# Chunk-by-chunk hand-off of the FFN inner activations between VectorE, ScalarE and TensorE

A Trainium2 kernel in raw Bass, reviewed for correctness before it was run.

## The reference

~~~python
import math
import jax, jax.numpy as jnp
from jax import lax
import numpy as np
D_MODEL = 1024
BATCH = 1
SEQ = 1024
DEPTH = 1
DEC_BATCH = 8
DEC_SEQ = 8
PAST_LEN = 4096
PAGE_SIZE = 128
A_HEADS = 6
A_HEAD_DIM = 64
A_WIDTH = A_HEADS * A_HEAD_DIM
DECAY_LORA = 64
ICLR_LORA = 64
GATE_LORA = 128
A_COLS = 3 * A_WIDTH + DECAY_LORA + ICLR_LORA + GATE_LORA
B_HEADS = 6
B_NOPE_DIM = 64
B_ROPE_DIM = 32
B_V_DIM = 64
B_WIDTH = B_HEADS * B_V_DIM
KV_RANK = 256
ROPE_BASE = 10000.0
B_COLS = B_HEADS * (B_NOPE_DIM + B_ROPE_DIM) + KV_RANK + B_ROPE_DIM
Q_BLOCK = 128
C_GROUPS = 4
C_GROUP_DIM = 64
C_WIDTH = C_GROUPS * C_GROUP_DIM
POOL_WINDOWS = (2, 4, 8, 16)
POOL_PREFIX = 15
IN_COLS = A_COLS + B_COLS + C_WIDTH
D_FF = 2816
CONV_WIDTH = 3
NORM_EPS = 1e-6
GN_EPS = A_HEAD_DIM * 1e-5
kernel_name = 'hymba_rwkv7_mla_pool_convglu_step'
def rmsnorm(x, g):
    xf = x.astype(jnp.float32)
    y = xf * lax.rsqrt(jnp.mean(xf * xf, axis=-1, keepdims=True) + NORM_EPS)
    return (y * g.astype(jnp.float32)).astype(x.dtype)
def rope_tables(pos):
    inv = ROPE_BASE ** (-jnp.arange(0, B_ROPE_DIM, 2, dtype=jnp.float32) / B_ROPE_DIM)
    ang = pos.astype(jnp.float32)[:, None] * inv[None, :]
    return jnp.cos(ang), jnp.sin(ang)
def apply_rope(x, cos, sin):
    xf = x.astype(jnp.float32)
    h = xf.shape[-1] // 2
    x1, x2 = xf[..., :h], xf[..., h:]
    return jnp.concatenate([x1 * cos - x2 * sin, x1 * sin + x2 * cos], axis=-1).astype(x.dtype)
def rwkv7_mix(pa, shift_prev, wkv_prev, p):
    Bn, T, _ = pa.shape
    prev = jnp.concatenate([shift_prev[:, None].astype(pa.dtype), pa[:, :-1]], axis=1)
    s = (pa + (prev - pa) * p['mu_shift']).astype(jnp.float32)
    o1, o2, o3 = A_WIDTH, 2 * A_WIDTH, 3 * A_WIDTH
    o4 = o3 + DECAY_LORA
    o5 = o4 + ICLR_LORA
    r, k, v = s[..., :o1], s[..., o1:o2], s[..., o2:o3]
    wd, ad, gd = s[..., o3:o4], s[..., o4:o5], s[..., o5:]
    w_log = -jax.nn.softplus(-(p['decay_w0'] + jnp.tanh(wd) @ p['decay_w2'])) - 0.5
    decay = jnp.exp(-jnp.exp(w_log))
    a = jax.nn.sigmoid(p['iclr_a0'] + ad @ p['iclr_a2'])
    g = jax.nn.sigmoid(gd) @ p['gate_g2']
    hd = lambda t: t.reshape(Bn, T, A_HEADS, A_HEAD_DIM)
    kk = hd(k * p['k_k'])
    kk = kk * lax.rsqrt(jnp.maximum(jnp.sum(kk * kk, axis=-1, keepdims=True), 1e-24))
    k = k * (1.0 + (a - 1.0) * p['k_a'])
    rh, kh, vh, wh, ah = hd(r), hd(k), hd(v), hd(decay), hd(a)
    xs = tuple(jnp.moveaxis(t, 1, 0) for t in (rh, wh, kh, vh, -kk, kk * ah))
    def step(S, inp):
        r_t, w_t, k_t, v_t, a_t, b_t = inp
        sa = jnp.einsum('bhij,bhj->bhi', S, a_t)
        S = S * w_t[:, :, None, :] + sa[..., None] * b_t[:, :, None, :] + v_t[..., None] * k_t[:, :, None, :]
        return S, jnp.einsum('bhij,bhj->bhi', S, r_t)
    S_T, ys = lax.scan(step, wkv_prev.astype(jnp.float32), xs)
    y = jnp.moveaxis(ys, 0, 1)
    mu = jnp.mean(y, axis=-1, keepdims=True)
    var = jnp.mean(jnp.square(y - mu), axis=-1, keepdims=True)
    y = ((y - mu) * lax.rsqrt(var + GN_EPS)).reshape(Bn, T, A_WIDTH) * p['lnx_w'] + p['lnx_b']
    bonus = (jnp.sum(rh * kh * p['r_k'], axis=-1, keepdims=True) * vh).reshape(Bn, T, A_WIDTH)
    out = (y + bonus) * g
    return out.astype(pa.dtype), pa[:, -1], S_T
def mla_mix(pb, pos, past, p):
    Bn, T, _ = pb.shape
    qn_end = B_HEADS * B_NOPE_DIM
    qr_end = qn_end + B_HEADS * B_ROPE_DIM
    c_end = qr_end + KV_RANK
    q_nope = pb[..., :qn_end].reshape(Bn, T, B_HEADS, B_NOPE_DIM)
    q_rope = pb[..., qn_end:qr_end].reshape(Bn, T, B_HEADS, B_ROPE_DIM)
    ckv = rmsnorm(pb[..., qr_end:c_end], p['kv_norm_g'])
    cos, sin = rope_tables(pos)
    q_rope = apply_rope(q_rope, cos[:, None], sin[:, None])
    kr = apply_rope(pb[..., c_end:], cos, sin)
    q_lat = jnp.einsum('bthd,chd->bthc', q_nope, p['w_uk'])
    scale = (B_NOPE_DIM + B_ROPE_DIM) ** -0.5
    f32 = jnp.float32
    if past is None:
        nb = T // Q_BLOCK
        blocks = lambda t: jnp.moveaxis(t.reshape((Bn, nb, Q_BLOCK) + t.shape[2:]), 1, 0)
        def attend(blk):
            ql, qr, qp = blk
            sc = (jnp.einsum('bqhc,bkc->bhqk', ql, ckv, preferred_element_type=f32)
                  + jnp.einsum('bqhr,bkr->bhqk', qr, kr, preferred_element_type=f32)) * scale
            sc = jnp.where(pos[None, :] <= qp[:, None], sc, -jnp.inf)
            pr = jax.nn.softmax(sc, axis=-1)
            return jnp.einsum('bhqk,bkc->bqhc', pr, ckv.astype(f32))
        o = lax.map(attend, (blocks(q_lat), blocks(q_rope), pos.reshape(nb, Q_BLOCK)))
        o_lat = jnp.moveaxis(o, 0, 1).reshape(Bn, T, B_HEADS, KV_RANK)
    else:
        ckv_past, kr_past = past
        L = ckv_past.shape[1]
        s_past = (jnp.einsum('bqhc,blc->bhql', q_lat, ckv_past, preferred_element_type=f32)
                  + jnp.einsum('bqhr,blr->bhql', q_rope, kr_past, preferred_element_type=f32)) * scale
        s_new = (jnp.einsum('bqhc,bkc->bhqk', q_lat, ckv, preferred_element_type=f32)
                 + jnp.einsum('bqhr,bkr->bhqk', q_rope, kr, preferred_element_type=f32)) * scale
        s_new = jnp.where(pos[None, :] <= pos[:, None], s_new, -jnp.inf)
        pr = jax.nn.softmax(jnp.concatenate([s_past, s_new], axis=-1), axis=-1)
        o_lat = (jnp.einsum('bhql,blc->bqhc', pr[..., :L], ckv_past.astype(f32))
                 + jnp.einsum('bhqk,bkc->bqhc', pr[..., L:], ckv.astype(f32)))
    out = jnp.einsum('bthc,chd->bthd', o_lat, p['w_uv']).reshape(Bn, T, B_WIDTH)
    return out.astype(pb.dtype), ckv, kr
def pool_mix(pc, pool_prev, pos, p):
    Bn, T, _ = pc.shape
    u = jnp.concatenate([pool_prev.astype(pc.dtype), pc], axis=1)
    uf = u.astype(jnp.float32)
    cs = jnp.concatenate([jnp.zeros((Bn, 1, C_WIDTH), jnp.float32), jnp.cumsum(uf, axis=1)], axis=1)
    end = cs[:, POOL_PREFIX + 1:]
    groups = []
    for gi, w in enumerate(POOL_WINDOWS):
        sl = slice(gi * C_GROUP_DIM, (gi + 1) * C_GROUP_DIM)
        start = cs[:, POOL_PREFIX + 1 - w:POOL_PREFIX + 1 - w + T, sl]
        cnt = jnp.minimum(pos + 1, w).astype(jnp.float32)[None, :, None]
        groups.append((end[..., sl] - start) / cnt - uf[:, POOL_PREFIX:, sl])
    d = jnp.stack(groups, axis=2)
    y = jnp.einsum('btgc,gcd->btgd', d, p['pool_w']).reshape(Bn, T, C_WIDTH) * p['pool_scale']
    return y.astype(pc.dtype), u[:, -POOL_PREFIX:]
def conv_ffn(xn, conv_prev, p):
    Bn, T, _ = xn.shape
    h = xn @ p['w_up']
    up, gate = h[..., :D_FF], h[..., D_FF:]
    gx = jnp.concatenate([conv_prev.astype(h.dtype), gate], axis=1)
    gc = p['conv_b'] + p['conv_w'][0] * gx[:, 0:T]
    for j in range(1, CONV_WIDTH):
        gc = gc + p['conv_w'][j] * gx[:, j:j + T]
    hh = jax.nn.silu(gc) * up
    return hh @ p['w_down'], gx[:, T:]
def decoder_layer(x, pos, shift_prev, wkv_prev, pool_prev, conv_prev, mla_past, p):
    xn = rmsnorm(x, p['g_mix'])
    proj = xn @ p['w_in']
    pa = proj[..., :A_COLS]
    pb = proj[..., A_COLS:A_COLS + B_COLS]
    pc = proj[..., A_COLS + B_COLS:]
    ya, shift_new, wkv_new = rwkv7_mix(pa, shift_prev, wkv_prev, p)
    yb, ckv_new, kr_new = mla_mix(pb, pos, mla_past, p)
    yc, pool_new = pool_mix(pc, pool_prev, pos, p)
    x = x + jnp.concatenate([ya, yb, yc], axis=-1) @ p['w_out']
    yf, conv_new = conv_ffn(rmsnorm(x, p['g_ffn']), conv_prev, p)
    x = x + yf
    return x, (ckv_new, kr_new, wkv_new, shift_new, pool_new, conv_new)
def stack_layers(outs, i):
    return jnp.stack([o[i] for o in outs], axis=0)
def setup_inputs(seed: int = 0) -> dict:
    key = jax.random.key(seed)
    ks = jax.random.split(key, 40)
    f32 = jnp.float32
    nrm = lambda k, shape, sc: jax.random.normal(k, shape, f32) * sc
    n_pages = PAST_LEN // PAGE_SIZE
    n_pool = (DEC_BATCH * n_pages * 5) // 4
    page_table = jax.random.permutation(ks[4], n_pool)[:DEC_BATCH * n_pages].reshape(DEC_BATCH, n_pages).astype(jnp.int32)
    return {
        'x_prompt': nrm(ks[0], (BATCH, SEQ, D_MODEL), 1.0),
        'x_sample': nrm(ks[1], (DEC_BATCH, DEC_SEQ, D_MODEL), 1.0),
        'cache_kv_latent': nrm(ks[2], (DEPTH, n_pool, PAGE_SIZE, KV_RANK), 1.0),
        'cache_k_rope': nrm(ks[3], (DEPTH, n_pool, PAGE_SIZE, B_ROPE_DIM), 1.0),
        'page_table': page_table,
        'state_wkv': nrm(ks[5], (DEPTH, DEC_BATCH, A_HEADS, A_HEAD_DIM, A_HEAD_DIM), 0.5),
        'state_shift': nrm(ks[6], (DEPTH, DEC_BATCH, A_COLS), 1.0),
        'state_pool': nrm(ks[7], (DEPTH, DEC_BATCH, POOL_PREFIX, C_WIDTH), 1.0),
        'state_conv': nrm(ks[8], (DEPTH, DEC_BATCH, CONV_WIDTH - 1, D_FF), 1.0),
        'norm_mix_g': 1.0 + nrm(ks[9], (DEPTH, D_MODEL), 0.05),
        'w_in': nrm(ks[10], (DEPTH, D_MODEL, IN_COLS), D_MODEL ** -0.5),
        'mu_shift': jax.random.uniform(ks[11], (DEPTH, A_COLS), f32),
        'decay_w0': -2.0 + nrm(ks[12], (DEPTH, A_WIDTH), 0.5),
        'decay_w2': nrm(ks[13], (DEPTH, DECAY_LORA, A_WIDTH), DECAY_LORA ** -0.5),
        'iclr_a0': nrm(ks[14], (DEPTH, A_WIDTH), 0.1),
        'iclr_a2': nrm(ks[15], (DEPTH, ICLR_LORA, A_WIDTH), ICLR_LORA ** -0.5),
        'gate_g2': nrm(ks[16], (DEPTH, GATE_LORA, A_WIDTH), GATE_LORA ** -0.5),
        'k_k': 0.85 + nrm(ks[17], (DEPTH, A_WIDTH), 0.05),
        'k_a': 1.0 + nrm(ks[18], (DEPTH, A_WIDTH), 0.05),
        'r_k': nrm(ks[19], (DEPTH, A_HEADS, A_HEAD_DIM), 0.1),
        'lnx_w': 1.0 + nrm(ks[20], (DEPTH, A_WIDTH), 0.05),
        'lnx_b': nrm(ks[21], (DEPTH, A_WIDTH), 0.02),
        'kv_norm_g': 1.0 + nrm(ks[22], (DEPTH, KV_RANK), 0.05),
        'w_uk': nrm(ks[23], (DEPTH, KV_RANK, B_HEADS, B_NOPE_DIM), KV_RANK ** -0.5),
        'w_uv': nrm(ks[24], (DEPTH, KV_RANK, B_HEADS, B_V_DIM), KV_RANK ** -0.5),
        'pool_w': nrm(ks[25], (DEPTH, C_GROUPS, C_GROUP_DIM, C_GROUP_DIM), C_GROUP_DIM ** -0.5),
        'pool_scale': 1.0 + nrm(ks[26], (DEPTH, C_WIDTH), 0.1),
        'w_out': nrm(ks[27], (DEPTH, D_MODEL, D_MODEL), D_MODEL ** -0.5),
        'norm_ffn_g': 1.0 + nrm(ks[28], (DEPTH, D_MODEL), 0.05),
        'w_up': nrm(ks[29], (DEPTH, D_MODEL, 2 * D_FF), D_MODEL ** -0.5),
        'conv_w': nrm(ks[30], (DEPTH, CONV_WIDTH, D_FF), CONV_WIDTH ** -0.5),
        'conv_b': nrm(ks[31], (DEPTH, D_FF), 0.02),
        'w_down': nrm(ks[32], (DEPTH, D_FF, D_MODEL), D_FF ** -0.5),
        'norm_final_g': 1.0 + nrm(ks[33], (D_MODEL,), 0.05),
    }
def reference(x_prompt, x_sample, cache_kv_latent, cache_k_rope, page_table, state_wkv, state_shift,
              state_pool, state_conv, norm_mix_g, w_in, mu_shift, decay_w0, decay_w2, iclr_a0, iclr_a2,
              gate_g2, k_k, k_a, r_k, lnx_w, lnx_b, kv_norm_g, w_uk, w_uv, pool_w, pool_scale, w_out,
              norm_ffn_g, w_up, conv_w, conv_b, w_down, norm_final_g):
    Bp, Tp, _ = x_prompt.shape
    Bs, Ts, _ = x_sample.shape
    past_len = page_table.shape[1] * PAGE_SIZE
    pos_p = jnp.arange(Tp, dtype=jnp.int32)
    pos_s = past_len + jnp.arange(Ts, dtype=jnp.int32)
    dt = x_prompt.dtype
    zero_shift = jnp.zeros((Bp, A_COLS), dt)
    zero_wkv = jnp.zeros((Bp, A_HEADS, A_HEAD_DIM, A_HEAD_DIM), jnp.float32)
    zero_pool = jnp.zeros((Bp, POOL_PREFIX, C_WIDTH), dt)
    zero_conv = jnp.zeros((Bp, CONV_WIDTH - 1, D_FF), dt)
    xp, xs = x_prompt, x_sample
    outs_p, outs_s = [], []
    for l in range(DEPTH):
        p = dict(g_mix=norm_mix_g[l], w_in=w_in[l], mu_shift=mu_shift[l], decay_w0=decay_w0[l],
                 decay_w2=decay_w2[l], iclr_a0=iclr_a0[l], iclr_a2=iclr_a2[l], gate_g2=gate_g2[l],
                 k_k=k_k[l], k_a=k_a[l], r_k=r_k[l], lnx_w=lnx_w[l], lnx_b=lnx_b[l],
                 kv_norm_g=kv_norm_g[l], w_uk=w_uk[l], w_uv=w_uv[l], pool_w=pool_w[l],
                 pool_scale=pool_scale[l], w_out=w_out[l], g_ffn=norm_ffn_g[l], w_up=w_up[l],
                 conv_w=conv_w[l], conv_b=conv_b[l], w_down=w_down[l])
        xp, st_p = decoder_layer(xp, pos_p, zero_shift, zero_wkv, zero_pool, zero_conv, None, p)
        ckv_past = cache_kv_latent[l][page_table].reshape(Bs, past_len, KV_RANK)
        kr_past = cache_k_rope[l][page_table].reshape(Bs, past_len, B_ROPE_DIM)
        xs, st_s = decoder_layer(xs, pos_s, state_shift[l], state_wkv[l], state_pool[l], state_conv[l],
                                 (ckv_past, kr_past), p)
        outs_p.append(st_p)
        outs_s.append(st_s)
    y_prompt = rmsnorm(xp, norm_final_g)
    y_sample = rmsnorm(xs, norm_final_g)
    return (y_prompt, y_sample,
            stack_layers(outs_p, 0), stack_layers(outs_p, 1), stack_layers(outs_p, 2),
            stack_layers(outs_p, 3), stack_layers(outs_p, 4), stack_layers(outs_p, 5),
            stack_layers(outs_s, 0), stack_layers(outs_s, 1), stack_layers(outs_s, 2),
            stack_layers(outs_s, 3), stack_layers(outs_s, 4), stack_layers(outs_s, 5))
_drawn_inputs = setup_inputs
def setup_inputs(seed=0):
    import zlib
    import numpy as np
    out = dict(_drawn_inputs(seed))
    spreads = {}
    factors = {'cache_kv_latent': 3.638,
     'cache_k_rope': 6.767,
     'k_k': 3.243,
     'lnx_w': 3.591,
     'lnx_b': 8.0,
     'conv_b': 6.088}
    for name, (base, spread) in spreads.items():
        noise = np.random.default_rng([zlib.crc32(name.encode()), seed]).standard_normal(out[name].shape)
        drawn = base * np.exp(spread * noise) if base else spread * noise
        out[name] = __import__('jax').numpy.asarray(drawn.astype(out[name].dtype))
    for name, factor in factors.items():
        out[name] = (out[name] * factor).astype(out[name].dtype)
    return out
~~~

## The kernel before

This version passed the check below.

Parts that the change does not touch are left out, as marked.

~~~python
from contextlib import ExitStack
import numpy as np
import concourse.bass as bass
from concourse import mybir
ALU = mybir.AluOpType
ACT = mybir.ActivationFunctionType
AX_X = mybir.AxisListType.X
AX_XY = mybir.AxisListType.XY
F32 = mybir.dt.float32
F32R = mybir.dt.float32r
I32 = mybir.dt.int32
P = 128
D = 1024
KD = D // P
SEQ = 1024
NB = 8
TS = 8
NS = NB * TS
T = SEQ + NS
TT = (T + P - 1) // P
TPAD = TT * P
NPAGE = 32
PAGE = 128
NPOOL = 320
H = 6
HD = 64
AW = H * HD
A_COLS = 3 * AW + 256
A_TILES = A_COLS // P
RANK = 256
ROPE = 32
CW = 256
PRE = 15
DFF = 2816
FT = DFF // P
EPS = 1e-6
GN_EPS = HD * 1e-5
SCALE = float(HD + ROPE) ** -0.5
CHUNK = 64
DECAY = -float(np.exp(-0.5))
CH = [(0, 384), (384, 384), (768, 320)]
NEG = -1e30
OUT_SHAPES = [(1, SEQ, D), (NB, TS, D), (1, 1, SEQ, RANK), (1, 1, SEQ, ROPE), (1, 1, H, HD, HD), (1, 1, A_COLS),
              (1, 1, PRE, CW), (1, 1, 2, DFF), (1, NB, TS, RANK), (1, NB, TS, ROPE), (1, NB, H, HD, HD),
              (1, NB, A_COLS), (1, NB, PRE, CW), (1, NB, 2, DFF)]
VEC = {}
# ... lines 47 to 49 left out
NVEC = sum(n for _, n in VEC.values())
CONST = {}
# ... lines 52 to 55 left out
NCONST = sum(n for _, n in CONST.values())
def constants():
# ... lines 58 to 89 left out
    pos = np.concatenate([np.arange(SEQ), NPAGE * PAGE + np.tile(np.arange(TS), NB)]).astype(f)
    inv = (f(10000.0) ** (-np.arange(0, ROPE, 2, dtype=f) / f(ROPE))).astype(f)
    ang = (pos[:, None] * inv[None]).astype(f)
    rope = np.stack([np.tile(np.cos(ang).T, (8, 1)), np.tile(np.sin(ang).T, (8, 1))], 1).astype(f)
# ... lines 94 to 107 left out
def build(nc, I, outs, upto="all"):
# ... lines 109 to 111 left out
    with ctx:
        def sb(name, words, dt=F32, parts=P):
            return ctx.enter_context(nc.sbuf_tensor(name, [parts, words], dt))
        stage_sems = []
        def sem(name):
            stage_sems.append(nc.alloc_semaphore(name))
            return stage_sems[-1]
        YR = 6
        s_po, s_wo, s_co = (nc.alloc_semaphore(n) for n in ("pool_shift_out", "states_out", "history_out"))
        s_nat = nc.alloc_semaphore("rows_out")
        s_y = [nc.alloc_semaphore(f"final_out{i}") for i in range(YR)]
        s_xo = [nc.alloc_semaphore(f"x_spilled{i}") for i in range(3)]
        w_in_sem, s_w, s_wu = ([nc.alloc_semaphore(f"{n}{i}") for i in range(k)]
# ... lines 125 to 129 left out
        banks8 = ctx.enter_context(nc.psum_tensor("bank", [P, 8 * 512], F32))
        PS = [banks8[:, 512 * i:512 * (i + 1)] for i in range(8)]
        R0 = 0
        RA = R0 + KD * T
        RS = RA + KD * T
        RC = RS + A_TILES * TPAD
        RW = RC + (NCONST + 7) // 8 * 8
        RM = RW + 4 * KD * P
        RK_ = RM + 1632
        WORK = 15296
# ... lines 140 to 154 left out
        spill = nc.dram_tensor("residual_spill", (P, KD, T), F32, kind="Internal").ap()
# ... lines 156 to 175 left out
        poolT = piece(2 * 120).rearrange("p (m q) -> p m q", m=2)
        convT = piece(FT * 16).rearrange("p (m q) -> p m q", m=FT)
        stat = piece(32)
        epsc = piece(4)
# ... lines 180 to 200 left out
        XR = A_TILES * TPAD - 3 * D
# ... lines 202 to 204 left out
        STATES_AT = 4
        cw = Carve()
        XS = 4
# ... lines 208 to 224 left out
        with nc.Block() as block:
# ... lines 226 to 237 left out
            def norm_hi(act, i):
                n = rows_of(i)
                act.wait_ge(t_nrm, i + 1)
                for j in range(2):
                    nc.scalar.copy(xn[0][:, 4 * j:4 * j + 4, i * P:i * P + n],
                                   tiled(PS[4 * (i % 2) + 2 + j][:, :], 4)[:, :, 0:n]).then_inc(c_hi, 1)
            def norm_lo(dve, i):
                n = rows_of(i)
                for j in range(2):
                    dve.wait_ge(c_hi, 2 * i + j + 1)
                    at_ = (slice(None), slice(4 * j, 4 * j + 4), slice(i * P, i * P + n))
                    dve.tensor_tensor(xn[1][at_], tiled(PS[4 * (i % 2) + 2 + j][:, :], 4)[:, :, 0:n],
                                      xn[0][at_].bitcast(F32), ALU.subtract).then_inc(c_nrm, 1)
            @block.sync
            def _(sp):
# ... lines 253 to 270 left out
            def _(act):
                act.dma_start(g_rows, I["norm_mix_g"][0, :].partition_broadcast(P)).then_inc(s_g, 16)
                act.wait_ge(s_eps, 1)
                for i in range(TT):
# ... lines 275 to 283 left out
                    if i >= 1:
                        copy_raw(nc.scalar.copy, act, i - 1, 0)
                        norm_hi(act, i - 1)
                copy_raw(nc.scalar.copy, act, TT - 1, 0)
                norm_hi(act, TT - 1)
            @block.gpsimd
# ... lines 290 to 301 left out
            def _(dve):
                def copy_states():
# ... lines 304 to 309 left out
                    dve.tensor_copy(poolT[:, 1], PS[6][:, 342:462]).then_inc(c_st, 1)
                    dve.tensor_copy(convT, PS[7][:, 0:352].rearrange("p (m q) -> p m q", m=FT)).then_inc(c_st, 1)
                dve.memset(epsc[:, 0:1], EPS)
                dve.memset(epsc[:, 1:2], GN_EPS)
# ... lines 314 to 333 left out
            def _(pe):
                def turn_states():
# ... lines 336 to 343 left out
                    for m, n in enumerate((126, 120)):
                        pe.transpose(PS[6][:, 216 + 126 * m:216 + 126 * m + n], plrows[0:n, m * P:(m + 1) * P],
                                     ident[0:n, 0:n])
                    for m in range(FT):
                        last = pe.transpose(PS[7][:, 16 * m:16 * m + 16], cvrows[0:16, m * P:(m + 1) * P],
                                            ident[0:16, 0:16])
# ... lines 350 to 375 left out
        A, B = A_COLS, A_COLS + 864
# ... lines 377 to 386 left out
        LW = PRE + SEQ + NB * (PRE + TS)
        PW = 1 + SEQ + NB * (TS + 1)
# ... lines 389 to 407 left out
        def split_hi(i, m, raw, done, free, per):
            act = nc.scalar
            if i >= 2:
                act.wait_ge(free, per * (i - 1))
            act.copy(wsp[i % 2][0][:, 0:m[0], 0:m[1]], raw[:, 0:m[0], 0:m[1]]).then_inc(done, 1)
        def split_lo(i, m, raw, hi_done, done):
            dve = nc.vector
            dve.wait_ge(hi_done, i + 1)
            dve.tensor_tensor(wsp[i % 2][1][:, 0:m[0], 0:m[1]], raw[:, 0:m[0], 0:m[1]],
                              wsp[i % 2][0][:, 0:m[0], 0:m[1]].bitcast(F32), ALU.subtract).then_inc(done, 1)
        with nc.Block() as block:
            def in_hi(act, i):
# ... lines 420 to 447 left out
            def _(act):
                in_hi(act, 0)
                for i, (cols, (kind, j)) in enumerate(tiles):
# ... lines 451 to 465 left out
                    for c, (t0, n) in enumerate(CH):
# ... lines 467 to 469 left out
                        k = min(n, SEQ - t0)
                        ins = nc.scalar.copy(p_seq[0:m, t0:t0 + k], bank[0:m, 0:k])
                        if c == 2:
                            src = bank[0:m, k:k + NS]
                            if kind in ("rwkv", "pool"):
                                src = src.rearrange("p (b t) -> p b t", b=NB)
                            ins = nc.scalar.copy(s_seq, src)
                        ins.then_inc(proj_cp, 1)
            @block.gpsimd
# ... lines 479 to 489 left out
            def _(dve):
                in_lo(dve, 0)
                in_lo(dve, 1)
                for m in range(A_TILES):
# ... lines 494 to 499 left out
                    s_new = sT[:, m, SEQ:T].rearrange("p (b t) -> p b t", b=NB)
                    dve.tensor_tensor(sT[:, m, 0:SEQ], buf[:, 0:SEQ], p_cur, ALU.subtract).then_inc(diffed, 1)
                    dve.tensor_tensor(s_new, s_all[:, :, 0:TS], s_all[:, :, 1:], ALU.subtract).then_inc(diffed, 1)
                    dve.tensor_copy(shift_out[:, 0:1, m], p_cur[:, SEQ - 1:SEQ])
                    dve.tensor_copy(shift_out[:, 1:9, m], s_all[:, :, TS])
# ... lines 505 to 525 left out
                def differences(m):
                    u = pl[:, m]
                    for r, src in ((0, sumA), (HD, sumB)):
# ... lines 529 to 531 left out
                        for part in range(2):
# ... lines 533 to 535 left out
                            link(dve.scalar_tensor_tensor(out=x, in0=w, scalar=C("inv_w")[rows, m:m + 1], in1=x,
                                                          op0=ALU.mult, op1=ALU.subtract))
                for i in range(A_TILES + 2, len(tiles)):
                    in_lo(dve, i)
# ... lines 540 to 576 left out
        with nc.Block() as block:
# ... lines 578 to 605 left out
            def _(act):
# ... lines 607 to 612 left out
                for q, n in enumerate((30, 120, 120, 99)):
                    dst = po_nat[0:n, q] if q < 3 else sh_nat[0:n, :]
                    nc.scalar.copy(dst, PS[6][0:n, q * P:q * P + P]).then_inc(po_cp, 1)
                for m in range(2):
                    for c, (t0, n) in enumerate(CH):
# ... lines 618 to 620 left out
                for i in range(8):
                    act.wait_ge(v_mm, i + 1)
                    nc.scalar.copy(vnat[:, i], PS[i % 2][:, 0:AW]).then_inc(v_cp, 1)
            @block.gpsimd
            def _(pool):
# ... lines 626 to 725 left out
        NX = NB // 2
        NG = NPAGE // 4
        NPT = NG // 2 + 1
        NL = 6
        EARLY = 2
# ... lines 731 to 741 left out
        s_pg, s_nm, s_ra = (nc.alloc_semaphore("page_table_in"), nc.alloc_semaphore("tables_in"),
                            nc.alloc_semaphore("row_numbers_set"))
        s_k = [[nc.alloc_semaphore(f"rows_in{f}{i}") for i in range(NL)] for f in range(2)]
        s_kr2 = [[nc.alloc_semaphore(f"rope_rows_in{f}{i}") for i in range(NL)] for f in range(2)]
# ... lines 746 to 766 left out
        NQ = len(pairs)
# ... lines 768 to 815 left out
        with nc.Block() as block:
# ... lines 817 to 993 left out
            def _(act):
                def copy_keys(m):
                    for half, b in enumerate(banks_of["keys", m]):
                        act.wait_ge(keys_mm, 2 * m + half + 1)
                        for f in range(2):
                            rows = slice(HD * f, HD * f + HD)
                            nc.scalar.copy(kcat[2 * (m % 2) + f][rows, 512 * half:512 * half + 512],
                                           PS[b][rows, :]).then_inc(keys_cp, 1)
                def weights(it):
# ... lines 1003 to 1016 left out
                for q in range(NQ):
# ... lines 1018 to 1021 left out
                    for n, u in enumerate(units_of[q]):
                        copy_weights(nc.scalar.copy, act, u, 1)
                        if n == 0 and q + 1 < NQ:
                            weights(2 * q + 3)
# ... lines 1026 to 1028 left out
        QN = NX * P
        KB = RANK // 32 + 1
# ... lines 1031 to 1041 left out
        with nc.Block() as block:
# ... lines 1043 to 1089 left out
            def _(act):
                act.wait_ge(wu_t, 4)
                spread_w(nc.scalar.copy, 1).then_inc(wu_cp[1], 1)
                rope_queries(nc.scalar.mul, (0, 1))
                for m in range(3):
# ... lines 1095 to 1100 left out
        KT = 4 * RANK + P
        NK = 3
# ... lines 1103 to 1111 left out
        NSTEP = len(steps)
        LAST = NPT - 1
# ... lines 1114 to 1136 left out
        with nc.Block() as block:
# ... lines 1138 to 1312 left out
            def _(act):
# ... lines 1314 to 1328 left out
                def copy_weights(s):
# ... lines 1330 to 1332 left out
                    if steps[s][1] < LAST:
                        nc.scalar.copy(prT, banks8[:, 4 * 512:6 * 512]).then_inc(dp_cp, 1)
                    else:
                        nc.scalar.copy(prT[0:NS, 0:P], PS[4][0:NS, 0:P]).then_inc(dp_cp, 1)
                def copy_joined(x):
                    act.wait_ge(j_t, x + 1)
                    for k in range(2):
                        ins = nc.scalar.copy(o_t[:, k, x * P:(x + 1) * P], PS[5][:, k * P:(k + 1) * P])
                    ins.then_inc(j_cp, 1)
                for s in range(NSTEP):
# ... lines 1343 to 1352 left out
        AR = cw.take(3 * TT * 2 * P).rearrange("p (m i w t) -> p m i w t", m=3, i=TT, w=2)
# ... lines 1354 to 1574 left out
        NPT_ = TT - 1
# ... lines 1576 to 1605 left out
        ON_DVE = {"NQ", "NN", "MP", "T2", "T4", "T8", "H1", "H2", "H3", "RT", "G", "CH"}
        IN_PLACE = {"CH": "HS", "S": "YV"}
        TWO_BANKS = {"NQ", "NN", "MP", "RT", "G", "HS", "YV"}
# ... lines 1609 to 1836 left out
        def take_act(act, ops):
            for i, what, k in ops:
# ... lines 1839 to 1845 left out
                if what == "S":
                    ins = nc.scalar.copy(AR[:, :, i, 0, HD * k:HD * k + HD],
                                         b[:, 0:3 * HD].rearrange("p (m t) -> p m t", m=3))
                elif what == "AP":
                    ins = nc.scalar.copy(z.wu[:, 3:6], b[:, 0:3 * P].rearrange("p (h w) -> p h w", h=3))
                elif what == "nat" and k:
                    ins = nc.scalar.copy((z.nat_b, z.nat_k, z.nat_v)[k - 1], b[:, 0:AW])
                else:
                    dst = {"nat": z.am[:, :, 0:HD], "MV": z.am[:, :, HD:P], "P2": z.n2, "P4": z.n4, "P8": z.n8t,
                           "YT": z.off, "TT": z.tt}[what]
                    ins = nc.scalar.copy(dst, flat)
                ins.then_inc(rw_act, 1)
        def start_inverse(pool, i):
# ... lines 1859 to 1881 left out
        SL = sT[:, 3:5, 0:768].rearrange("p a (q c) -> p a q c", q=2)
# ... lines 1883 to 1893 left out
        PAIRS = [(what, m) for what in (0, 2, 1, 3, 4) for m in range(3)] + [("states", m) for m in range(3)]
# ... lines 1895 to 1897 left out
        TURN_AT = 2
# ... lines 1899 to 1909 left out
        with nc.Block() as block:
# ... lines 1911 to 2030 left out
            def _(act):
                take_act(act, sample_ops)
                for x in taken_by_act:
# ... lines 2034 to 2036 left out
                    if what == "states":
                        nc.scalar.copy(SL[:, :, :, m * P:(m + 1) * P],
                                       b[:, :].rearrange("p (a q c) -> p a q c", a=2, q=2)).then_inc(sm_act, 1)
                    elif what == "prompt":
                        nc.scalar.copy(hss_out, b[0:HD, 0:AW]).then_inc(sm_act, 1)
                    else:
                        dst = (wt[:, m], ut[:, m], AR[:, m, i8, 0])[what]
                        nc.scalar.copy(dst[:, 0:NS], b[:, 0:NS]).then_inc(sm_act, 1)
        if upto == "recur_s":
            return
# ... lines 2047 to 2053 left out
        NJ = len(jobs)
# ... lines 2055 to 2184 left out
        LO_NOW = 3
# ... lines 2186 to 2188 left out
        sqa, sqb = cw.take(T), cw.take(T)
        R1 = KD * T + (18 * FT + 7) // 8 * 8 + 2 * T
        rstd = sT_[:, R1:R1 + T]
        xn2 = split_pair("normed2T", RA, RS, KD * T, KD)
# ... lines 2193 to 2202 left out
        GROUPS = [4, 4, 4, 4, 4, 2]
        G = max(GROUPS)
        first_of = [sum(GROUPS[:i]) for i in range(len(GROUPS) + 1)]
        stream = []
        for gi, n in enumerate(GROUPS):
            for f in range(first_of[gi], first_of[gi] + n):
                stream.append(("gate", f))
                if f == first_of[gi] and gi:
                    stream += [("down", gi - 1, m) for m in range(KD)]
                stream.append(("up", f))
        LAST = len(stream)
        stream += [("last", i) for i in range(2)]
        NW = len(stream)
        nth = {"gate": 0, "up": 0, "down": 0, "last": 0}
        order = []
        for item in stream:
            order.append(nth[item[0]])
            nth[item[0]] += 1
        S2 = KD * T
        gend = sT_[:, S2:S2 + 18 * FT].rearrange("p (j f) -> p j f", f=FT)
        S2 += (18 * FT + 7) // 8 * 8
        cv, hraw = sT_[:, S2:S2 + T], sT_[:, S2 + T:S2 + 2 * T]
        assert S2 + 2 * T == R1
        h2 = split_pair("inner", RK_, RK_ + G * T, G * T, G)
        cw = Carve(2 * G * T)
        GW = 2 + SEQ + NB * (2 + TS)
        gring = [cw.take(GW) for _ in range(2)]
        wraw = ffn_raw
        SPREAD = (7, 6, 7)
        assert cw.at <= WORK - 3 * KD * P
        w_down = I["w_down"][0].rearrange("(f p) c -> p f c", p=P)
        w_hi, w_lo = sem("w_ffn_hi"), sem("w_ffn_lo")
        f_mm, f_gate, f_conv, f_steps, f_tanh, f_pre, f_st, f_up, f_hh, f_hl, f_dn = (
            sem("ffn_product"), sem("gate_copied"), sem("conv_done"), sem("conv_steps"), sem("silu_tanh"),
            sem("gate_prefix"), sem("gate_history"), sem("up_taken"), sem("inner_hi"), sem("inner_lo"),
            sem("down_added"))
        def rows_w(j):
            return KD if stream[j][0] != "down" else GROUPS[stream[j][1]]
        def slot_of(f):
            gi = max(i for i in range(len(GROUPS)) if first_of[i] <= f)
            return f - first_of[gi]
        def down_after(f):
            gi = max(i for i in range(len(GROUPS)) if first_of[i] <= f)
            return KD * gi
        f_last = first_of[-2]
        DOWN0 = 3 * KD * (len(GROUPS) - 1)
        halves_k = GROUPS[-1]
# ... lines 2250 to 2263 left out
        TILE_AT = {(c, m): 3 * (c - 1) + m // 2 - 1 for c in (1, 2) for m in (2, 4, 6)}
        with nc.Block() as block:
# ... lines 2266 to 2268 left out
            def ffn_hi(act, j):
# ... lines 2270 to 2272 left out
                if j >= LAST:
                    i = j - LAST
                    act.wait_ge(f_mm, 3 * (LAST - 1 + i))
                    nc.scalar.copy(wl[i][0], wl_raw[j % 3]).then_inc(w_hi, 1)
                    return
                split_hi(j, (rows_w(j), P), wraw[j % 3], w_hi, f_mm, 3)
            def ffn_lo(dve, j):
                if j >= LAST:
                    i = j - LAST
                    dve.wait_ge(w_hi, j + 1)
                    dve.tensor_tensor(wl[i][1], wl_raw[j % 3], wl[i][0].bitcast(F32), ALU.subtract).then_inc(w_lo, 1)
                    return
                split_lo(j, (rows_w(j), P), wraw[j % 3], w_hi, w_lo)
            @block.sync
            def _(sp):
# ... lines 2288 to 2294 left out
                for j, item in enumerate(stream):
# ... lines 2296 to 2299 left out
                    if item[0] == "last":
# ... lines 2301 to 2303 left out
                        continue
                    if item[0] == "down":
                        f0 = first_of[item[1]]
                        src = w_down[:, f0:f0 + rows_w(j), item[2] * P:(item[2] + 1) * P]
                    else:
# ... lines 2309 to 2328 left out
            def _(pe):
# ... lines 2330 to 2341 left out
                pe.wait_ge(w_lo, 1)
                for c, (t0, n) in enumerate(CH):
                    pe.wait_ge(op_cp, 3 * (KD - 1) + c)
                    for k in range(KD):
                        pe.wait_ge(n_hi, 3 * k + c + 1)
                        pe.matmul(PS[c][:, 0:n], wsp[0][0][:, k], xn2[0][:, k, t0:t0 + n], start=(k == 0), stop=False)
                        pe.matmul(PS[c][:, 0:n], wsp[0][1][:, k], xn2[0][:, k, t0:t0 + n], start=False, stop=False)
                for k in range(KD):
                    for c, (t0, n) in enumerate(CH):
                        pe.wait_ge(n_lo, 3 * k + c + 1)
                        last = pe.matmul(PS[c][:, 0:n], wsp[0][0][:, k], xn2[1][:, k, t0:t0 + n], start=False,
                                         stop=(k == KD - 1))
                        if k == KD - 1:
                            last.then_inc(f_mm, 1)
                def sums():
                    for c, (t0, n) in enumerate(CH):
                        pe.wait_ge(n_acc, 3 * (KD - 1) + c + 1)
                        pe.matmul(PS[7][32 * c:32 * c + 32, 0:n], ones[:, 0:32], sqa[:, t0:t0 + n], start=True,
                                  stop=True, skip_group_check=True).then_inc(n_mm, 1)
                def spread(c):
                    t0, n = CH[c]
                    pe.wait_ge(n_ri, 2)
                    if c == 2:
                        pe.wait_ge(n_cp, 1)
                    pe.matmul(PS[SPREAD[c]][:, 0:n], ones[32 * c:32 * c + 1, :], inv_rms[32 * c:32 * c + 1, 0:n],
                              start=True, stop=True).then_inc(n_sp, 1)
                sums()
                for j, item in enumerate(stream[:LAST]):
                    if j == 0:
                        continue
                    pe.wait_ge(w_lo, j + 1)
                    if item[0] == "down":
                        pe.wait_ge(f_hl, first_of[item[1] + 1])
                    x = h2 if item[0] == "down" else xn2
                    for c, (t0, n) in enumerate(CH):
                        g = 3 * j + c
                        if j == 1 and c == 0:
                            pe.wait_ge(op_cp, 3 * KD)
                        if j == 2 and c < 2:
                            pe.wait_ge(n_cp, 2 + c)
                        if g >= 8:
                            pj, pc = divmod(g - 8, 3)
                            done = {"gate": f_gate, "up": f_up, "down": f_dn}[stream[pj][0]]
                            pe.wait_ge(done, 3 * order[pj] + pc + 1)
                        for k in range(rows_w(j)):
                            last = product(pe, PS[g % 8][:, 0:n], [w[:, k] for w in wsp[j % 2]],
                                           [v[:, k, t0:t0 + n] for v in x], k == 0, k == rows_w(j) - 1)
                        last.then_inc(f_mm, 1)
                        if j == 1 and c == 1:
                            spread(0)
                            spread(1)
                        if j == 1 and c == 2:
                            spread(2)
                def turn_history():
                    pe.wait_ge(f_st, FT)
                    flat = gend.rearrange("p j f -> p (j f)")
                    for q, (a, n) in enumerate(((0, 44), (44, P), (44 + P, P), (44 + 2 * P, 96))):
                        last = pe.transpose(PS[7][0:n, q * P:(q + 1) * P], flat[:, a:a + n], ident)
                    last.then_inc(g_t, 1)
                def turn_rows(i):
                    n = rows_of(i)
                    pe.wait_ge(f_dn, DOWN0 + KD * (i // 3 + 1))
                    if i == 1:
                        pe.wait_ge(g_cp, 1)
                    if i >= 2:
                        pe.wait_ge(e_y, 2 * (i - 1))
                    for k in range(KD):
                        last = pe.transpose(PS[4 + 2 * (i % 2) + k // 4][0:n, (k % 4) * P:(k % 4 + 1) * P],
                                            xT[:, k, i * P:i * P + n], ident)
                    last.then_inc(e_t, 1)
                pe.wait_ge(f_hl, FT)
                for c, (t0, n) in enumerate(CH):
                    for m in range(KD):
                        g = KD * c + m
                        if c == 0:
                            pe.wait_ge(w_lo, LAST + m // 4 + 1)
                        if g >= 4:
                            pe.wait_ge(f_dn, DOWN0 + g - 3)
                        cols = slice((m % 4) * P, (m % 4 + 1) * P)
                        for k in range(halves_k):
                            last = product(pe, PS[g % 4][:, 0:n], [w[:, k, cols] for w in wl[m // 4]],
                                           [v[:, k, t0:t0 + n] for v in h2], k == 0, k == halves_k - 1)
                        last.then_inc(f_mm, 1)
                        if (c, m) == (1, 1):
                            turn_history()
                        if (c, m) in TILE_AT:
                            turn_rows(TILE_AT[c, m])
                for i in range(6, TT):
                    turn_rows(i)
            @block.gpsimd
            def _(pool):
                for c in range(3):
                    pool.wait_ge(n_sq, c + 1)
                    pool.sem_inc(n_acc, 1)
                for m in range(1, KD):
                    for c, (t0, n) in enumerate(CH):
                        pool.wait_ge(n_sq, 3 * m + c + 1)
                        nc.gpsimd.tensor_tensor(sqa[:, t0:t0 + n], sqa[:, t0:t0 + n], sqb[:, t0:t0 + n], ALU.add
                                                ).then_inc(n_acc, 1)
                pool.wait_ge(n_sp, 3)
                for j in range(2):
                    ins = nc.gpsimd.memset(gring[j][:, 0:2], 0.0)
                ins.then_inc(f_pre, 1)
                for f in range(FT):
                    if f >= 2:
                        pool.wait_ge(f_conv, f - 1)
                    nc.gpsimd.tensor_copy(seg(gring[f % 2], 2)[1][:, :, 0:2],
                                          convT[:, f].rearrange("p (b t) -> p b t", b=NB)).then_inc(f_pre, 1)
                    pool.wait_ge(f_gate, 3 * f + 3)
                    p_seq, s_seq = seg(gring[f % 2], 2)
                    nc.gpsimd.tensor_copy(gend[:, 0:2, f], p_seq[:, SEQ - 2:SEQ])
                    nc.gpsimd.tensor_copy(gend[:, 2:18, f].rearrange("p (b t) -> p b t", b=NB),
                                          s_seq[:, :, TS:TS + 2]).then_inc(f_st, 1)
            @block.scalar
            def _(act):
                def gate(j, f):
                    act.wait_ge(f_conv, f + 1)
                    if f >= 1:
                        act.wait_ge(f_hl, f)
                    nc.scalar.activation(hraw, cv, ACT.Tanh, scale=0.5).then_inc(f_tanh, 1)
                out_hi(act, 0)
                for c, k in parts:
                    t0, n = CH[c]
                    nc.scalar.copy(mx2[0][:, k, t0:t0 + n], mixT[:, k, t0:t0 + n]).then_inc(x_hi, 1)
                out_hi(act, 1)
                act.wait_ge(x_lo, KD * 3)
                for m in range(KD):
                    for c, (t0, n) in enumerate(CH):
                        act.wait_ge(op_cp, 3 * m + c + 1)
                        if m >= 2:
                            act.wait_ge(n_acc, 3 * (m - 1) + c + 1)
                        dst = sqa if m == 0 else sqb
                        nc.scalar.activation(dst[:, t0:t0 + n], xT[:, m, t0:t0 + n], ACT.Square).then_inc(n_sq, 1)
                        nc.scalar.activation(xn2[0][:, m, t0:t0 + n], xT[:, m, t0:t0 + n], ACT.Copy,
                                             scale=vec("norm_ffn_g", m)).then_inc(n_hi, 1)
                    if m + 2 < KD:
                        out_hi(act, m + 2)
                    else:
                        ffn_hi(act, m + 2 - KD)
                ffn_hi(act, 2)
                act.wait_ge(n_mm, 3)
                for rows, cols in rms_parts:
                    nc.scalar.activation(inv_rms[rows, cols], PS[7][rows, cols], ACT.Sqrt, scale=1.0 / D,
                                         bias=epsc[rows, 0:1]).then_inc(n_rt, 1)
                for c, (t0, n) in enumerate(CH):
                    act.wait_ge(n_sp, c + 1)
                    nc.scalar.copy(rstd[:, t0:t0 + n], PS[SPREAD[c]][:, 0:n]).then_inc(n_cp, 1)
                ffn_hi(act, 3)
                for j, item in enumerate(stream[:LAST]):
                    if item[0] == "gate":
                        gate(j, item[1])
                    elif item[0] == "up":
                        f = item[1]
                        act.wait_ge(f_up, 3 * f + 3)
                        if down_after(f):
                            act.wait_ge(f_dn, 3 * down_after(f))
                        nc.scalar.copy(h2[0][:, slot_of(f)], hraw).then_inc(f_hh, 1)
                    if 2 <= j < NW - 2:
                        ffn_hi(act, j + 2)
                def squares(i):
                    n = rows_of(i)
                    act.wait_ge(e_t, i + 1)
                    for j in range(2):
                        k = 2 * i + j
                        if k >= 1:
                            act.wait_ge(e_sq, k)
                        nc.scalar.activation(junk[0:n, :], PS[4 + 2 * (i % 2) + j][0:n, :], ACT.Square,
                                             accum_out=fs[0:n, i, j:j + 1]).then_inc(e_sq, 1)
                for i in range(TT):
                    n = rows_of(i)
                    squares(i)
                    act.wait_ge(e_sum, i + 1)
                    nc.scalar.activation(fs[0:n, i, 3:4], fs[0:n, i, 2:3], ACT.Sqrt, scale=1.0 / D,
                                         bias=epsc[0:n, 0:1]).then_inc(e_rt, 1)
            @block.vector
            def _(dve):
                link = chain(dve, f_steps)
                def take_gate(j, f):
                    if f >= 2:
                        dve.wait_ge(f_st, f - 1)
                    p_seq, s_seq = seg(gring[f % 2], 2)
                    for c, (t0, n) in enumerate(CH):
                        g = 3 * j + c
                        dve.wait_ge(f_mm, g + 1)
                        k = min(n, SEQ - t0)
                        ins = dve.tensor_tensor(p_seq[:, t0:t0 + k], PS[g % 8][:, 0:k], rstd[:, t0:t0 + k], ALU.mult)
                        if c == 2:
                            by_seq = [x.rearrange("p (b t) -> p b t", b=NB)
                                      for x in (PS[g % 8][:, k:k + NS], rstd[:, SEQ:T])]
                            ins = dve.tensor_tensor(s_seq[:, :, 2:], by_seq[0], by_seq[1], ALU.mult)
                        ins.then_inc(f_gate, 1)
                def conv(f):
                    p_all = gring[f % 2][:, 0:2 + SEQ]
                    s_all = seg(gring[f % 2], 2)[1]
                    cv_s = cv[:, SEQ:T].rearrange("p (b t) -> p b t", b=NB)
                    dve.wait_ge(f_gate, 3 * f + 3)
                    dve.wait_ge(f_pre, f + 2)
                    for t in range(3):
                        w = vec("conv_w", t * FT + f)
                        if t == 0:
                            dve.tensor_scalar(cv[:, 0:SEQ], p_all[:, 0:SEQ], w, vec("conv_b", f), ALU.mult, ALU.add)
                            link(dve.tensor_scalar(cv_s, s_all[:, :, 0:TS], w, vec("conv_b", f), ALU.mult, ALU.add))
                        else:
                            dve.scalar_tensor_tensor(out=cv[:, 0:SEQ], in0=p_all[:, t:t + SEQ], scalar=w,
                                                     in1=cv[:, 0:SEQ], op0=ALU.mult, op1=ALU.add)
                            ins = dve.scalar_tensor_tensor(out=cv_s, in0=s_all[:, :, t:t + TS], scalar=w, in1=cv_s,
                                                           op0=ALU.mult, op1=ALU.add)
                            if t == 1:
                                link(ins)
                            else:
                                ins.then_inc(f_conv, 1)
                def inner(j, f):
                    dve.wait_ge(f_tanh, f + 1)
                    link(dve.scalar_tensor_tensor(out=hraw, in0=hraw, scalar=1.0, in1=cv, op0=ALU.add,
                                                  op1=ALU.mult))
                    link(dve.tensor_tensor(hraw, hraw, rstd, ALU.mult))
                    for c, (t0, n) in enumerate(CH):
                        g = 3 * j + c
                        dve.wait_ge(f_mm, g + 1)
                        dve.scalar_tensor_tensor(out=hraw[:, t0:t0 + n], in0=PS[g % 8][:, 0:n], scalar=0.5,
                                                 in1=hraw[:, t0:t0 + n], op0=ALU.mult, op1=ALU.mult
                                                 ).then_inc(f_up, 1)
                    dve.wait_ge(f_hh, f + 1)
                    dve.tensor_tensor(h2[1][:, slot_of(f)], hraw, h2[0][:, slot_of(f)].bitcast(F32), ALU.subtract
                                      ).then_inc(f_hl, 1)
                def scaled_lo(m):
                    for c, (t0, n) in enumerate(CH):
                        dve.wait_ge(n_hi, 3 * m + c + 1)
                        dve.scalar_tensor_tensor(out=xn2[1][:, m, t0:t0 + n], in0=xT[:, m, t0:t0 + n],
                                                 scalar=vec("norm_ffn_g", m),
                                                 in1=xn2[0][:, m, t0:t0 + n].bitcast(F32), op0=ALU.mult,
                                                 op1=ALU.subtract).then_inc(n_lo, 1)
                split_lo(0, (KD, P), w_out_raw[0], ow_hi, ow_lo)
                for j, (c, k) in enumerate(parts):
                    t0, n = CH[c]
                    dve.wait_ge(x_hi, j + 1)
                    dve.tensor_tensor(mx2[1][:, k, t0:t0 + n], mixT[:, k, t0:t0 + n],
                                      mx2[0][:, k, t0:t0 + n].bitcast(F32), ALU.subtract).then_inc(x_lo, 1)
                split_lo(1, (KD, P), w_out_raw[1], ow_hi, ow_lo)
                for m in range(KD):
                    for c, (t0, n) in enumerate(CH):
                        g = 3 * m + c
                        dve.wait_ge(op_mm, g + 1)
                        dve.tensor_tensor(xT[:, m, t0:t0 + n], PS[g % 5][:, 0:n], xT[:, m, t0:t0 + n], ALU.add
                                          ).then_inc(op_cp, 1)
                    if m + 2 < KD:
                        split_lo(m + 2, (KD, P), w_out_raw[m % 2], ow_hi, ow_lo)
                    if m == KD - 2:
                        ffn_lo(dve, 0)
                    if 1 <= m <= LO_NOW:
                        scaled_lo(m - 1)
                for m in range(LO_NOW, KD):
                    scaled_lo(m)
                ffn_lo(dve, 1)
                ffn_lo(dve, 2)
                for j, (rows, cols) in enumerate(rms_parts):
# ... lines 2598 to 2656 left out
def kernel(**inputs):
# ... lines 2658 to 2663 left out
    for name, a in {**inputs, **constants()}.items():
        a = _np.ascontiguousarray(a)
        arrays[f"in_{name}_dram"] = a
        args[name] = nc.dram_tensor(f"in_{name}_dram", a.shape, _mybir.dt.from_np(a.dtype), kind="ExternalInput").ap()
    outs = [nc.dram_tensor(f"out_{i}_dram", shape, _mybir.dt.float32, kind="ExternalOutput").ap()
# ... lines 2669 to 2673 left out
~~~

## The change

The inner activations of the gated FFN are split into a high and a low part. That split used to be done once per feature tile over all 1088 tokens, and TensorE waited for the whole tile before any down projection. The change performs the high copy and the low residue per token chunk of `CH`, so `f_hh` and `f_hl` now count three per feature tile. ScalarE can copy chunk 0 while VectorE still multiplies later chunks, and a down product of chunk `c` starts as soon as chunk `c` is ready. All waits on the two semaphores are rescaled to match.

~~~diff
--- before.py
+++ after.py
@@ -2369,13 +2369,13 @@
                 for j, item in enumerate(stream[:LAST]):
                     if j == 0:
                         continue
                     pe.wait_ge(w_lo, j + 1)
-                    if item[0] == "down":
-                        pe.wait_ge(f_hl, first_of[item[1] + 1])
                     x = h2 if item[0] == "down" else xn2
                     for c, (t0, n) in enumerate(CH):
                         g = 3 * j + c
+                        if item[0] == "down":
+                            pe.wait_ge(f_hl, 3 * first_of[item[1] + 1] - 2 + c)
                         if j == 1 and c == 0:
                             pe.wait_ge(op_cp, 3 * KD)
                         if j == 2 and c < 2:
                             pe.wait_ge(n_cp, 2 + c)
@@ -2408,10 +2408,10 @@
                     for k in range(KD):
                         last = pe.transpose(PS[4 + 2 * (i % 2) + k // 4][0:n, (k % 4) * P:(k % 4 + 1) * P],
                                             xT[:, k, i * P:i * P + n], ident)
                     last.then_inc(e_t, 1)
-                pe.wait_ge(f_hl, FT)
                 for c, (t0, n) in enumerate(CH):
+                    pe.wait_ge(f_hl, 3 * FT - 2 + c)
                     for m in range(KD):
                         g = KD * c + m
                         if c == 0:
                             pe.wait_ge(w_lo, LAST + m // 4 + 1)
@@ -2456,9 +2456,9 @@
             def _(act):
                 def gate(j, f):
                     act.wait_ge(f_conv, f + 1)
                     if f >= 1:
-                        act.wait_ge(f_hl, f)
+                        act.wait_ge(f_hl, 3 * f)
                     nc.scalar.activation(hraw, cv, ACT.Tanh, scale=0.5).then_inc(f_tanh, 1)
                 out_hi(act, 0)
                 for c, k in parts:
                     t0, n = CH[c]
@@ -2491,12 +2491,13 @@
                     if item[0] == "gate":
                         gate(j, item[1])
                     elif item[0] == "up":
                         f = item[1]
-                        act.wait_ge(f_up, 3 * f + 3)
                         if down_after(f):
                             act.wait_ge(f_dn, 3 * down_after(f))
-                        nc.scalar.copy(h2[0][:, slot_of(f)], hraw).then_inc(f_hh, 1)
+                        for c, (t0, n) in enumerate(CH):
+                            act.wait_ge(f_up, 3 * f + c + 1)
+                            nc.scalar.copy(h2[0][:, slot_of(f), t0:t0 + n], hraw[:, t0:t0 + n]).then_inc(f_hh, 1)
                     if 2 <= j < NW - 2:
                         ffn_hi(act, j + 2)
                 def squares(i):
                     n = rows_of(i)
@@ -2554,17 +2555,24 @@
                     dve.wait_ge(f_tanh, f + 1)
                     link(dve.scalar_tensor_tensor(out=hraw, in0=hraw, scalar=1.0, in1=cv, op0=ALU.add,
                                                   op1=ALU.mult))
                     link(dve.tensor_tensor(hraw, hraw, rstd, ALU.mult))
+                    def residue(c):
+                        t0, n = CH[c]
+                        dve.wait_ge(f_hh, 3 * f + c + 1)
+                        dve.tensor_tensor(h2[1][:, slot_of(f), t0:t0 + n], hraw[:, t0:t0 + n],
+                                          h2[0][:, slot_of(f), t0:t0 + n].bitcast(F32), ALU.subtract
+                                          ).then_inc(f_hl, 1)
                     for c, (t0, n) in enumerate(CH):
                         g = 3 * j + c
                         dve.wait_ge(f_mm, g + 1)
                         dve.scalar_tensor_tensor(out=hraw[:, t0:t0 + n], in0=PS[g % 8][:, 0:n], scalar=0.5,
                                                  in1=hraw[:, t0:t0 + n], op0=ALU.mult, op1=ALU.mult
                                                  ).then_inc(f_up, 1)
-                    dve.wait_ge(f_hh, f + 1)
-                    dve.tensor_tensor(h2[1][:, slot_of(f)], hraw, h2[0][:, slot_of(f)].bitcast(F32), ALU.subtract
-                                      ).then_inc(f_hl, 1)
+                        if c == 1:
+                            residue(0)
+                    residue(1)
+                    residue(2)
                 def scaled_lo(m):
                     for c, (t0, n) in enumerate(CH):
                         dve.wait_ge(n_hi, 3 * m + c + 1)
                         dve.scalar_tensor_tensor(out=xn2[1][:, m, t0:t0 + n], in0=xT[:, m, t0:t0 + n],
~~~

## The check

The check is the build for the chip, then a run in the instruction-level simulator with its race detector on. The run must end, and the outputs must be finite and agree with the reference within bounds. The ways it can end:

A. it passes
B. a data race: two accesses to the same memory (SBUF, PSUM or DRAM) that nothing orders, a PSUM bank conflict among them
C. a semaphore race: a wait that different increments can meet, or an increment or clear that is not ordered with a wait and can change what the wait sees
D. deadlock or hang: instructions wait on each other for ever, whether the build finds the cycle, the simulator stops, or the run times out
E. NaN or inf turns up in an output or on the way
F. wrong values: finite, but they differ from the reference by more than the check allows
G. a read of memory that was never written or still holds another tile's data, or an access out of bounds
H. the build refuses the kernel: no space, an operand or instruction that the hardware rules do not allow, or a check of the builder such as low-precision accumulation
I. the chip stops the program with an error

## The review, before the run

**Counts.** `residue` increments `f_hl` once per chunk, so it reaches 66 over 22 tiles. For a group ending at tile F, `3 * first_of[item[1] + 1] - 2 + c` equals 3(F-1)+c+1, which is the residue of chunk c of the last tile. The last phase uses `3 * FT - 2 + c`, giving 64, 65 and 66. ScalarE's `act.wait_ge(f_hl, 3 * f)` covers every residue of tile f-1 before Tanh overwrites `hraw`. `f_hh` is waited at 3f+c+1 and has one writer. All of these agree.

**`hraw` and `h2`.** ScalarE copies chunk c after `f_up >= 3f+c+1`, while VectorE writes only later, disjoint columns. Each residue waits for `f_hh`, which follows `f_up`, so VectorE's read of its own product is ordered as well. TensorE reads chunk c of both halves after `f_hl`, and that chain includes ScalarE's copy. Slot reuse stays guarded by `f_dn >= 3 * down_after(f)`, now taken before the copies.

**Deadlock.** VectorE issues chunks 0 and 1, then waits for `f_hh` of chunk 0. ScalarE needs only `f_up` of chunk 0 and the earlier downs for that copy. Those downs precede this `up` in the stream, and the old code depended on the same order. Chunk 2 of the up product needs nothing from this residue. No cycle is visible.

**PSUM in the main loop.** Every product with g >= 8 waits explicitly for the reader of g-8, so starting a down product earlier is safe there.

**PSUM at the entry to the last phase.** This place deserves the least trust. The last phase restarts its numbering with `PS[g % 4]`, and its only bank guard is `if g >= 4: pe.wait_ge(f_dn, ...)`. The first four products therefore relied on the old `pe.wait_ge(f_hl, FT)`, which also proved that VectorE had finished reading the banks of the final up product.

`stream[:LAST]` has 8 + 4·16 + 12 = 84 items, so the final up product is j = 83 with g = 249, 250 and 251. These fall in banks 1, 2 and 3. VectorE's order for f = 21 is now: read bank 1, read bank 2, `residue(0)`, read bank 3, `residue(1)`, `residue(2)`.

TensorE enters at c = 0 with `f_hl >= 64`, which `residue(0)` meets. That covers banks 1 and 2 by program order, and bank 0 through the earlier gate. It does not cover the read of bank 3, which comes after `residue(0)`. At m = 3 TensorE writes `PS[3]` with a start matmul and no `f_dn` wait.

The remaining wait is `w_lo >= LAST + 1`, met by `ffn_lo(84)`. The VectorE loop is not shown. ScalarE does `ffn_hi(j + 2)` at item j, so the matching `ffn_lo(84)` most likely sits at j = 82, before `inner(83, 21)`. If so, it orders nothing about bank 3.

The old read of `PS[3]` and the new write are then unordered. In time, three products of six matmuls precede the write, so VectorE would probably finish first and the values would come out right. A detector that follows semaphores would still report it. The Trainium skill's PSUM page says an engine pair must be guarded by bank and quadrant, because the hardware does not arbitrate.

**Later banks.** From m = 4 on, `f_dn` orders each bank after VectorE's adds, which follow `inner`. Banks 4 to 7, used by `turn_rows` and `turn_history`, were last read well before.

**Numerics, shapes, build.** The arithmetic is the same, sliced by columns. Slices of `slot_of(f), t0:t0 + n` match on both sides, and the three chunks cover all 1088 columns, so nothing is left unwritten.

Chances: A 20%, B 72%, C 2%, D 2%, E 0.5%, F 2%, G 0.5%, H 0.5%, I 0.5%.

Forecast: B.

## The result

The version failed with a data race.

~~~text
PsumBankConflict: PSUM bank conflict (core 0): PE WRITE(bank) and the earlier DVE READ(bank) both use PSUM bank 3, partitions 0-31, and nothing orders them: the earlier instruction is DVE instruction #1710 and engine PE is only synchronized with DVE instructions through #1709. Two engines may not access one 2048-byte PSUM bank within the same 32-partition quadrant at the same time, reads included and whether or not their bytes overlap (here partitions 0-127 on DVE and 0-127 on PE): the bank is one single-ported RAM per partition and the hardware does not arbitrate. On trn2 the NEFF runs to completion and NRT reports TRAINIUM_NC_ERROR_TYPE_PSUM_COLLISION (NRT_EXEC_COMPLETED_WITH_ERR, code 1004), a colliding read can return corrupted data and a colliding Activation or DVE write is mostly dropped; measured for every pairing of a PE write, an Activation read or write and a DVE read or write in one block, clean across quadrants and across banks. Order the two with a semaphore wait, or put them on different banks. (neuron-cc's scheduler fences such pairs, in a pass concourse does not run; Tile serializes the accesses to each PSUM bank.)
Prior Instruction I-21447 : DVE TensorScalarPtr wait:S[ffn_product]>=252 out=[dt.float32@rwkv_streamsT_51_set+10960:[[12672, 128], [1, 320]]] in=[dt.float32@bank_set+1536:[[4096, 128], [1, 320]], 0.5, dt.float32@rwkv_streamsT_51_set+10960:[[12672, 128], [1, 320]]] op0=AluOpType.mult reverse0=False op1=AluOpType.mult reverse1=False apply_transpose=False is_tensor_scalar_addr=False is_scalar_tensor_tensor=True is_tensor_tensor_scan=False negate_second_output=False  update:S[up_taken]++1
Current Instruction I-19017 :  PE Matmult wait:S[w_ffn_lo]>=85 out=[dt.float32@bank_set+1536:[[4096, 128], [1, 384]]] in=[dt.float32r@inner_hi_13019_set:[[4352, 128], [1, 384]], dt.float32r@down_last0_hi_13021_set+384:[[1024, 128], [1, 128]]] start_tensor_calc=True stop_tensor_calc=False tile_size=(128, 128) tile_position=(0, 0) 
~~~

## The repair

A later version passed the same check. Against the failing version:

~~~diff
--- before.py
+++ after.py
@@ -2409,18 +2409,20 @@
                         last = pe.transpose(PS[4 + 2 * (i % 2) + k // 4][0:n, (k % 4) * P:(k % 4 + 1) * P],
                                             xT[:, k, i * P:i * P + n], ident)
                     last.then_inc(e_t, 1)
                 for c, (t0, n) in enumerate(CH):
                     pe.wait_ge(f_hl, 3 * FT - 2 + c)
                     for m in range(KD):
                         g = KD * c + m
                         if c == 0:
                             pe.wait_ge(w_lo, LAST + m // 4 + 1)
+                        if g == 1:
+                            pe.wait_ge(f_up, 3 * FT)
                         if g >= 4:
                             pe.wait_ge(f_dn, DOWN0 + g - 3)
                         cols = slice((m % 4) * P, (m % 4 + 1) * P)
                         for k in range(halves_k):
                             last = product(pe, PS[g % 4][:, 0:n], [w[:, k, cols] for w in wl[m // 4]],
                                            [v[:, k, t0:t0 + n] for v in h2], k == 0, k == halves_k - 1)
                         last.then_inc(f_mm, 1)
                         if (c, m) == (1, 1):
                             turn_history()
~~~

## Why

**The fault.** Before the change, TensorE entered the last phase behind `pe.wait_ge(f_hl, FT)`. VectorE raised `f_hl` for a tile only after all three reads of the up product. That wait therefore did two jobs: it showed that `h2` was ready, and it showed that the PSUM banks of the last up product had been read.

The change moved `residue(0)` ahead of the chunk 2 read in `inner` (`if c == 1: residue(0)`). It also weakened the entry wait to `pe.wait_ge(f_hl, 3 * FT - 2 + c)`. The first job is still done chunk by chunk. The second is lost for chunk 2.

**The arithmetic.** `stream[:LAST]` holds 22 gates, 22 ups and 5·8 downs, which is 84 items. The last one, j = 83, is the up product of f = 21, with g = 249, 250 and 251 in banks 1, 2 and 3 (`PS[g % 8]`).

VectorE's order there is:

1. read bank 1
2. read bank 2
3. `residue(0)`, which makes `f_hl` 64
4. read bank 3
5. `residue(1)` and `residue(2)`

At c = 0 TensorE waits for `f_hl` ≥ 64 and then, for m = 0 to 3, writes `PS[0]` to `PS[3]` (`PS[g % 4]`). The guard `if g >= 4` covers none of these four.

**The message.** The prior instruction waits `S[ffn_product]>=252`, so g = 251. It reads 320 columns at offset 1536, which is 3·512 and so bank 3. It raises `up_taken`, so it is the chunk 2 multiply.

The current instruction waits `S[w_ffn_lo]>=85`, which is `LAST + 0 + 1`. Its weights start at +384, so m = 3 and g = 3.

TensorE is synchronized "through #1709" and the read is #1710. That matches `residue(0)` standing directly before the read. It also shows that the 85th `w_lo` increment comes before the read, so that wait does not help.

**The repair.** `if g == 1: pe.wait_ge(f_up, 3 * FT)` removes the fault. `f_up` gains three per tile, and its 66th increment is attached to the bank 3 read itself. TensorE therefore cannot write `PS[3]` until that read is complete. This is real ordering on the contested access, so it cures the race and does not merely silence the check.

It adds no cycle. The read needs `f_mm` ≥ 252, raised by TensorE's earlier stream products. The `residue(0)` before it needs ScalarE's copy of chunk 0, whose own waits are `f_up` of that chunk, raised earlier in `inner`, and earlier downs. The repaired version passed, and these two lines are its only change, so the rest of the chunked hand-off had no further fault that the check sees.

The wait stands earlier than the count requires. Bank 0 was last read by the gate of f = 21, before `inner`. Banks 1 and 2 are read before `residue(0)`. By this count a wait at g == 3 would still put the bank 3 read before the write of `PS[3]` (not run). Why g == 1 was chosen, and what either place costs in time, is not shown.

## On a chip

The code leaves the pair unordered on a chip too, and the Trainium skill's PSUM page says hardware does not arbitrate such an overlap: the run ends with status 1004 and a colliding read can return wrong data. Whether the two would meet in time is not shown; TensorE first runs three products into other banks while VectorE's next step after `residue(0)` is this read, so harm may be rare.

## The review in hindsight

The review was right, and named the very access that the tool reported: TensorE's write of `PS[3]` at m = 3 against VectorE's read of bank 3 for the chunk 2 multiply.

The deciding step was to ask what else the removed `pe.wait_ge(f_hl, FT)` had proved. It then counted 84 stream items to place g = 251 in bank 3, and laid out VectorE's new order with `residue(0)` before that read.

The one open point was the `w_lo` wait. With the VectorE loop left out, the review inferred from ScalarE's `ffn_hi(j + 2)` that `ffn_lo(84)` precedes `inner(83, 21)` and marked this as only likely. The tool's "through #1709" beside `S[w_ffn_lo]>=85` confirms it. No real flaw shows.

## What to carry to other kernels

When a semaphore is split into finer steps, list everything the old coarse wait proved, including reads that finished before its increment in the producer's program order. A wait kept for data readiness may also have been the only guard on a PSUM bank. Look hardest where bank numbering restarts between phases: count which bank each of the last products used, and find for each first write without its own guard the semaphore that covers the last read.
